# A change to a kernel

A Trainium2 kernel in raw Bass. Each change is traced through the code before it is run; then its result is given, and at the end why.

## The inputs

From the reference program:

~~~python
D_MODEL = 1024
BATCH = 1
SEQ = 256
DEPTH = 2
CHUNK = 64
EPS = 1e-6
GM_WIDTH = 1024
GM_GROUPS = 4
GM_BLOCK = 128
MLA_HEADS = 8
MLA_NOPE = 128
MLA_ROPE = 64
MLA_VDIM = 128
MLA_QK_DIM = MLA_NOPE + MLA_ROPE
MLA_Q_RANK = 384
MLA_KV_RANK = 256
MLA_WIDTH = MLA_HEADS * MLA_VDIM
ROPE_THETA = 10000.0
Q_BLOCK = 128
LRU_WIDTH = 1280
LRU_BLOCKS = 16
LRU_BW = LRU_WIDTH // LRU_BLOCKS
LRU_C = 8.0
CONV_W = 4
IN_SIZES = (GM_WIDTH, GM_WIDTH, GM_WIDTH, MLA_Q_RANK, MLA_KV_RANK, MLA_ROPE, MLA_WIDTH,
            LRU_WIDTH, LRU_WIDTH, D_MODEL, D_MODEL, D_MODEL)
N_IN = sum(IN_SIZES)
N_A = DEPTH // 2
N_B = DEPTH - N_A
POOL_WINDOWS = (2, 4, 8, 16)
POOL_GROUP = D_MODEL // len(POOL_WINDOWS)
N_HEADS = 16
HEAD_DIM = 64
N_KV_GROUPS = 4
HEADS_PER_GROUP = N_HEADS // N_KV_GROUPS
CMP_STRIDE = 16
CMP_LEN = 2 * CMP_STRIDE
CMP_HIDDEN = 128
SLC_BLOCK = 64
N_SELECT = 16
WINDOW = 512
Q_BLOCK_2 = 64
N_BRANCH = 3
ROPE_THETA_2 = 500000.0
ROT_DIM = HEAD_DIM // 4
D_FF = 2816
def setup_inputs(seed=0):
    out = dict(first_inputs(seed))
    for name, value in second_inputs(seed + 1).items():
        if name != "x":
            out[name + "_2"] = value
    return out
def setup_inputs(seed=0):
    import zlib
    import numpy as np
    out = dict(_drawn_inputs(seed))
    spreads = {}
    factors = {'gm_ln_g': 4.464,
     'gm_ln_b': 4.127,
     'gm_bs': 3.979,
     'mla_q_norm_g': 8.0,
     'mla_kv_norm_g': 8.0,
     'lru_b_a': 42.332,
     'lru_b_x': 24.612,
     'norm_kv_2': 8.0,
     'cmp_pos_k_2': 8.0,
     'cmp_pos_v_2': 4.129,
     'ffn_conv_b_2': 4.882,
     'norm_ple_2': 8.0}
    for name, (base, spread) in spreads.items():
        noise = np.random.default_rng([zlib.crc32(name.encode()), seed]).standard_normal(out[name].shape)
        drawn = base * np.exp(spread * noise) if base else spread * noise
        out[name] = __import__('jax').numpy.asarray(drawn.astype(out[name].dtype))
    for name, factor in factors.items():
        out[name] = (out[name] * factor).astype(out[name].dtype)
    return out
~~~

## The kernel

This version passes the check below. Parts that the changes do not touch are left out, as marked.

~~~python
import math
from collections import defaultdict
from contextlib import ExitStack
import numpy as np
import concourse.bass as bass
from concourse import mybir
F32 = mybir.dt.float32
F32R = mybir.dt.float32r
I32 = mybir.dt.int32
ACT = mybir.ActivationFunctionType
ALU = mybir.AluOpType
AX = mybir.AxisListType
P = 128
D = 1024
TOK = 256
# ... lines 16 to 86 left out
for _name, _n in (("ident", P), ("eps", 1), ("ones", P), ("swap1", P), ("swap2", P), ("cos1", TOK), ("sin1", TOK),
# ... lines 88 to 92 left out
def shape_constants():
# ... lines 94 to 107 left out
    put("swap2", s)
# ... lines 109 to 120 left out
    put("cmo1", np.where(e <= q + P, 0.0, -1e30))
    put("cmo0", np.where(e <= q, 0.0, -1e30))
    put("eps", EPS)
    d = np.arange(P) % 64
    inv2 = (np.float32(500000.0) ** (-np.arange(0, 16, 2, dtype=np.float32) / np.float32(16))).astype(np.float32)
    f = np.zeros((P, 4), np.float32)
    f[:, 0] = np.where(d < 16, inv2[d % 8], 0.0)
    f[:, 1] = np.where(d < 8, -1.0, np.where(d < 16, 1.0, 0.0))
    put("freq", f)
    t = np.arange(TOK)
    pools = []
    for win in (2, 4, 8, 16):
        a = ((t[:, None] <= t[None, :]) & (t[:, None] > t[None, :] - win)) / np.minimum(t[None, :] + 1, win)
        a = (a - np.eye(TOK)).astype(np.float32)
        pools += [a[0:P, 0:TOK], a[P:TOK, P:TOK]]
    return np.concatenate([c] + pools, axis=1)
LAYER_ROWS = (("pre", KT), ("qn", 3), ("kvn", 2), ("cw", CONV1 * LT), ("cb", LT),
              ("ba", LT), ("bx", LT), ("lam", LT))
ROW = {}
_at = 0
for _name, _n in LAYER_ROWS:
# ... lines 142 to 153 stand in the diff
        self.eng, self.name = eng, name
        self.n = defaultdict(int)
    def value(self, key, more=0):
        return self.n[key] + more
    def given(self, key, k=1):
        self.n[key] += k
        return k
    def taken(self, key, k=1):
        self.n[key] += k
        return self.n[key]
    def bank(self, ring, j=0):
        return (self.n[ring] + j) % 4 + (0 if ring == "J" else 4)
    def turn(self, ring, j=0):
        return (self.n[ring] + j) // 4 + 1
    def go(self, key, k):
        self.n[key] += k
def program(nc, slots, ins, out):
    ctx = ExitStack()
    with ctx:
        def sb(name, shape, dt=F32):
            return ctx.enter_context(nc.sbuf_tensor(name, shape, dt))
# ... lines 175 to 197 left out
        sink = sb("sink", [P, 1])
# ... lines 199 to 203 left out
        o = overlay(
# ... lines 205 to 210 left out
            [kb(20), ("S1", [P, HEADS, TOK], F32), ("S0", [P, HEADS, P], F32), ("p0T", [P, HEADS, P], F32),
# ... lines 212 to 229 left out
            [kb(17), ("ident_r", [P, P], F32R), ("causal_r", [P, P], F32R), ("rtmp", [P, 2, TOK], F32),
# ... lines 231 to 239 left out
        ps = [ctx.enter_context(nc.psum_tensor(f"bank{b}", [P, 512], F32)) for b in range(8)]
        sems = {n: ctx.enter_context(nc.semaphore(n)) for n in (
            [f"raw_full{b}" for b in range(RING)] + ["hi_done", "w_split", "w_begun"]
            + [f"full{b}" for b in range(8)] + [f"free{b}" for b in range(8)]
            + ["const_in", "const_first", "x_in0", "x_in1", "post_in", "final_in", "rows_zero", "rows_in", "rows_first", "par_ready", "x_part", "sq_part",
               "sq_bias", "root", "inverse", "diag_ready",  "mean_sq",
               "h_hi_done", "h_ready", "act_part", "dve_step", "act_step", "conv_ready", "cq_raw", "cq_f", "c_hi_done",
# ... lines 247 to 254 left out
        full, free = ([sems[f"{k}{b}"] for b in range(8)] for k in ("full", "free"))
# ... lines 256 to 258 left out
        S1, S0, p0T, p1T, zb, yb_hi, yb_lo = (o[k] for k in ("S1", "S0", "p0T", "p1T", "zb", "yb_hi", "yb_lo"))
# ... lines 260 to 275 left out
        ident_r, causal_r, h2_hi, h2_lo, gtT = (o[k] for k in ("ident_r", "causal_r", "h2_hi", "h2_lo", "gtT"))
# ... lines 277 to 480 left out
        def _(pe):
# ... lines 482 to 496 left out
            def features(j, job, cols, act, k0=0, start=True, stop=True, ready=None, tiles=KT,
# ... lines 498 to 501 left out
                banks = [w.bank("J", job + t) for t in range(len(cols))]
                if start:
                    for t, bank in enumerate(banks):
                        pe.wait_ge(free[bank], w.turn("J", job + t))
# ... lines 506 to 519 left out
            def queries(j, job):
                slot = w.n["S"] + j
                for half, n in ((0, 2), (1, 1)):
                    banks = [w.bank("J", job + 2 * half + t) for t in range(n)]
                    for t, bank in enumerate(banks):
                        pe.wait_ge(free[bank], w.turn("J", job + 2 * half + t))
# ... lines 526 to 533 left out
            def tokens(j, job, act, k0=0, start=True, stop=True, ready=None, tiles=KT):
                slot = w.n["S"] + j
                k_tiles, n = SLOTS[slot]
                banks = [w.bank("J", job + t) for t in range(TT)]
                if start:
                    for t, bank in enumerate(banks):
                        pe.wait_ge(free[bank], w.turn("J", job + t))
# ... lines 541 to 562 left out
            def filled(ins, b):
                ins.then_inc(sems[f"full{b}"], 1)
                w.go("K", 1)
# ... lines 566 to 579 left out
            def transposes(blocks):
# ... lines 581 to 583 left out
                filled(mm, b)
            def keys_values(j, job, act):
# ... lines 586 to 588 left out
                for t in range(4):
                    bank = w.bank("J", job + t)
                    pe.wait_ge(free[bank], w.turn("J", job + t))
# ... lines 592 to 595 left out
                for t in range(TT):
                    bank = w.bank("J", job + 4 + t)
                    pe.wait_ge(free[bank], w.turn("J", job + 4 + t))
# ... lines 599 to 607 left out
            for l in range(L):
# ... lines 609 to 622 left out
                for job, t0, n in ((6, 0, 3), (7, 3, 2)):
                    b = w.bank("J", job)
                    pe.wait_ge(free[b], w.turn("J", job))
# ... lines 626 to 631 left out
                for t in range(LT):
                    rep, o_ = t // 5, t % 5
                    near = [(n, i_) for n, (oo, i_) in enumerate(PAIRS) if oo == o_]
                    for g in range(2):
# ... lines 636 to 639 left out
                        filled(mm, b)
                b = side()
                pe.wait_ge(free[w.bank("J", 5)], w.turn("J", 5) + 1)
                filled(pe.matmul(acc(b), c["swap1"], kr[:, :], start=True, stop=True), b)
# ... lines 644 to 650 left out
                for j in range(4):
                    b = side()
                    pe.wait_ge(free[w.bank("J", 3 * j - 10)], w.turn("J", 3 * j - 10) + 1)
                    filled(pe.matmul(acc(b), c["swap1"], qr[:, j, :], start=True, stop=True), b)
# ... lines 655 to 659 left out
                for j in range(4):
# ... lines 661 to 666 left out
                    filled(mm, b)
                for j in range(2):
# ... lines 669 to 674 left out
                    filled(mm, b)
# ... lines 676 to 682 left out
                for j in range(2):
                    transposes([S0[:, 4 * j + n, :] for n in range(4)])
                pe.wait_ge(sems["p_ready"], w.taken("p_ready"))
                def turn_pair(j):
                    transposes([S1[:, 2 * j + n, k * P:(k + 1) * P] for n in range(2) for k in range(TT)])
                def pv(j, behind):
                    pe.wait_ge(free[w.bank("K", -behind)], w.turn("K", -behind) + 1)
                    for n in range(2):
# ... lines 691 to 697 left out
                        filled(mm, b)
# ... lines 699 to 723 left out
                for t in range(KT):
# ... lines 725 to 728 left out
                    filled(mm, b)
# ... lines 730 to 792 left out
                mm.then_inc(sems[f"full{bank}"], 1)
            w.go("J", 4)
            def ffn(l):
                if l:
                    ple_product(1)
                turn_x()
                for i in range(FT // 2):
                    features(0, 0, TWO, h, ready="h_ready")
                    features(1, 2, TWO, h)
                    w.go("S", 2), w.go("J", 4)
                w.go("f_ready", FT)
                for n in range(2):
                    for j, (k, tiles) in enumerate(DOWN):
                        tokens(j, 2 * n, (y2_hi, y2_lo), k0=k, start=j == 0, stop=j == 5,
                               ready=None if n else "f_ready", tiles=FT)
                    w.go("S", 6)
                w.go("J", 4)
                turn_x()
                wide_square("ple", h, "h_ready")
            ffn(0)
            k0 = w.n["K"]
# ... lines 814 to 820 stand in the diff
            b = job("bias")
            for n in range(2):
                for k in range(16):
                    mm = pe.matmul(ps[b][:, n:1 + n], w1[:, n, k, :],
                                   par[:, ROW2["posv" if n else "posk"] + k:ROW2["posv" if n else "posk"] + k + 1],
                                   start=(k == 0), stop=(k == 15))
            filled(mm, b)
            assert w.n["K"] == k0 + NSA_AT["norm0"]
            turn_x()
            for j in range(4):
                features(j, 2 * j, TWO, h, ready=None if j else "h_ready")
            pe.wait_ge(sems["cc_ready"], w.taken("cc_ready"))
            b = job("hidden")
            for n in range(2):
                for k in range(16):
                    mm = pe.matmul(ps[b][:, 64 * n:64 * n + 60].rearrange("p (g n) -> p g n", g=4), w1[:, n, k, :],
                                   cc[:, n, :, 2 * k:2 * k + 225:16], start=(k == 0), stop=(k == 15))
            filled(mm, b)
            for u in range(2):
                b = job(f"keys{u}")
                for f in range(2):
                    pe.wait_ge(free[w.bank("J", 4 + 2 * u + f)], w.turn("J", 4 + 2 * u + f) + 1)
                    mm = pe.matmul(ps[b][:, f * TOK:(f + 1) * TOK], c["swap2"], kr2[:, 2 * u + f, :], start=True, stop=True)
                filled(mm, b)
# ... lines 845 to 847 left out
            h2 = (h2_hi, h2_lo)
            pe.wait_ge(sems["h2_ready"], KT)
            features(0, 0, [plain(0, 48)], h2, width=48)
            gate_job = w.n["J"]
            w.go("S", 1), w.go("J", 1)
            pe.wait_ge(sems["ge_ready"], w.taken("ge_ready"))
            b = job("kc")
            filled(pe.matmul(ps[b][:, 0:60], w2[:, 0, :], ge[:, 2, :], start=True, stop=True), b)
            b = job("vc")
            for g in range(NG):
                mm = pe.matmul(ps[b][0:NCMP, g * HD:(g + 1) * HD], ge[:, 3, g * NCMP:(g + 1) * NCMP], w2[:, 1, 0:HD],
                               start=True, stop=True)
            filled(mm, b)
            def query(g):
                features(g, 2 * g, TWO, h2)
            def swap(g):
                b = job(f"swap{g}")
                for f in range(2):
                    pe.wait_ge(free[w.bank("J", 2 * g + f)], w.turn("J", 2 * g + f) + 1)
                    mm = pe.matmul(ps[b][:, f * TOK:(f + 1) * TOK], c["swap2"], q2[:, 2 * g + f, :], start=True, stop=True)
                filled(mm, b)
# ... lines 869 to 887 stand in the diff
                    b = job(f"X{g}.{n}")
                    emptied(f"S{g}.{n}")
                    transposes_at(b, [T1[:, r, n, a, k * P:(k + 1) * P] for a in range(2) for k in range(TT)])
                for u in range(2):
                    b = job(f"X{g}.{4 + u}")
                    emptied(f"S{g}.{4 + u}")
                    transposes_at(b, [T0[:, r, 2 * u + n, a, :] for n in range(2) for a in range(2)])
            def transposes_at(b, blocks):
                for n, src in enumerate(blocks):
                    mm = pe.transpose(ps[b][:, n * P:(n + 1) * P], src, c["ident"])
                filled(mm, b)
            def values2(g):
                for qt, jobs in ((1, range(4)), (0, range(4, 6))):
                    b = job(f"V{g}.{qt}")
                    for n in jobs:
                        emptied(f"X{g}.{n}")
                    for n in range(4):
                        for a in range(2):
                            o_ = ps[b][:, (a * 4 + n) * HD:(a * 4 + n + 1) * HD]
                            for k in range(qt + 1):
                                pt = t0T[:, n, a, :] if qt == 0 else t1T[:, n, 2 * a + k, :]
# ... lines 909 to 915 stand in the diff
                              start=True, stop=False)
# ... lines 917 to 933 stand in the diff
                        if k == KT - 1:
                            mm.then_inc(sems[f"full{bank}"], 1)
            query(0)
            b = job("gates")
            pe.wait_ge(free[gate_job % 4], gate_job // 4 + 2)
            for t in range(TT):
                mm = pe.transpose(ps[b][:, 48 * t:48 * t + 48], gtT[0:48, t * P:(t + 1) * P], c["ident"][0:48, 0:48])
            filled(mm, b)
            b = job("kc_swap")
            emptied("kc")
            filled(pe.matmul(ps[b][:, 0:60], c["swap2"], kcd[:, 0:60], start=True, stop=True), b)
            query(1)
            swap(0)
            query(2)
            swap(1)
# ... lines 949 to 958 stand in the diff
            for qt in range(TT):
                for t in range(KT):
                    at = (qt * NH + 2 * t) * 16
                    mm = pe.matmul(ps[b][:, at:at + 32].rearrange("p (a k) -> p a k", a=2), q2[:, t, qt * P:(qt + 1) * P],
# ... lines 963 to 989 stand in the diff
        @block.scalar
        def _(act):
            w = Walk(act, "act")
            def hi(j, half, ahead=2):
                slot = w.n["S"] + j + ahead
                if slot < len(SLOTS):
                    piece, b, size = piece_of(slot, half)
                    act.wait_ge(sems[f"raw_full{b}"], landed(piece))
                    act.copy(w_hi[b][:, 0:size], raw[b][:, 0:size]).then_inc(sems["hi_done"], 1)
            def evac(ring, j, dst, func=None, scale=1.0, bias=0.0, width=TOK, rows_=P, src=None):
                b = w.bank(ring, j)
                act.wait_ge(full[b], w.turn(ring, j))
                ins_ = act.activation(dst, ps[b][0:rows_, 0:width] if src is None else src(ps[b]),
                                      func or ACT.Identity, bias=bias, scale=scale)
                ins_.then_inc(free[w.bank(ring, j)], 1)
            def first_of(ring, j, dst, func, bias=0.0, scale=1.0):
                b = w.bank(ring, j)
                act.wait_ge(full[b], w.turn(ring, j))
                act.activation(dst, acc(b), func, bias=bias, scale=scale)\
                    .then_inc(sems["act_part"], w.given("act_part"))
            def square(n, t, src):
# ... lines 1011 to 1046 left out
            act.copy(sink[:, :], c["ident"][:, 0:1])
# ... lines 1048 to 1065 left out
            for l in range(L):
                if l:
                    split_h(lambda k: vec(l, "pre", k))
                for i in range(5):
                    if l == 0 and i == 1:
                        w.go("K", 3)
                        act.wait_ge(sems["decay_part"], w.taken("decay_part"))
                        act.activation(dt1[:, 1, :, :], dt1[:, 0, :, :], ACT.Exp)\
# ... lines 1074 to 1083 left out
                job = 0
                for j, nt in enumerate((2, 1, 2)):
                    for n in range(2):
                        hi(j, n)
                    for n in range(nt):
                        b = w.bank("J", job)
                        act.wait_ge(full[b], w.turn("J", job))
                        act.activation(m[:, job, :], acc(b), ACT.Square).then_inc(sems["cq_raw"], w.given("cq_raw"))
                        evac("J", job, cqv[:, job, :])
                        job += 1
# ... lines 1094 to 1099 left out
                for t in range(LT):
                    if t == 2:
                        for k, n in enumerate((QR, KVR)):
                            b = w.bank("J", 6 + k)
                            act.wait_ge(full[b], w.turn("J", 6 + k))
                            act.activation(hf[:, k, :], acc(b), ACT.Sqrt, bias=c["eps"], scale=1.0 / n)\
# ... lines 1106 to 1139 left out
                for first, S, col in ((True, S0, 8), (False, S1, 0)):
                    act.wait_ge(sems["s_ready"], w.taken("s_ready"))
                    for hd in range(HEADS):
                        ins_ = act.activation(S[:, hd, :], S[:, hd, :], ACT.Exp, bias=sm[:, 1, col + hd:col + hd + 1],
# ... lines 1144 to 1319 left out
            def at(name):
                return NSA_AT[name] - (w.n["K"] - k0)
            w.go("K", 1)
            split_h(lambda k: col(ROW2["kv"] + k), keep=True)
            act.copy(ident_r[:, :], c["ident"])
            act.copy(causal_r[:, :], c["causal1"][:, P:TOK]).then_inc(sems["masks_r"], 1)
# ... lines 1326 to 1346 left out
                        evac("J", 2 * j + n, kr2[:, 2 * (j - 2) + n, :])
                    else:
                        evac("J", 2 * j + n, vsw[:, n, j - 4, :])
                if j == 1:
                    act.drain().then_inc(sems["cc_ready"], w.given("cc_ready"))
                if j in (1, 2):
                    split_h2(range(4 * j - 4, 4 * j))
                if j == 3:
                    act.wait_ge(sems["gelu_ask"], w.taken("gelu_ask"))
                    act.activation(ge[:, 2:4, :], ge[:, 2:4, :], ACT.Tanh, scale=math.sqrt(2 / math.pi))\
                        .then_inc(sems["gelu_done"], w.given("gelu_done"))
            w.go("S", 6), w.go("J", 12)
            hi(0, 0)
            hi(0, 1)
            evac("J", 0, gtT[0:48, :], ACT.Sigmoid, rows_=48)
            w.go("S", 1), w.go("J", 1)
            evac("K", at("kc"), kcd[:, 0:60], width=60)
            b = w.bank("K", at("vc"))
            act.wait_ge(full[b], w.turn("K", at("vc")))
            act.wait_ge(sems["nsa_zero"], 1)
            for n in range(4):
# ... lines 1368 to 1381 stand in the diff
                            dst, src, e = T1[:, r, i, a, :], ps[b][:, a * TOK:(a + 1) * TOK], 8 + 2 * i + a
# ... lines 1383 to 1422 stand in the diff
            w.go("K", len(NSA_JOBS) - 5)
            ffn(1)
        @block.vector
        def _(dve):
            w = Walk(dve, "dve")
            def lo(j, half, ahead=2):
                slot = w.n["S"] + j + ahead
                if slot < len(SLOTS):
                    piece, b, size = piece_of(slot, half)
                    dve.wait_ge(sems["hi_done"], piece + 1)
                    dve.tensor_tensor(w_lo[b][:, 0:size], raw[b][:, 0:size], w_hi[b][:, 0:size].bitcast(F32),
                                      ALU.subtract).then_inc(sems["w_split"], 1)
            def bias(t, order=QUARTERS):
                dve.wait_ge(sems["sq_part"], w.value("sq_part", order.index((0, t)) + 1))
                dve.tensor_scalar(st[:, 4 + t:5 + t], st[:, 2 * t:2 * t + 1], 1.0 / D, EPS, ALU.mult, ALU.add)\
                    .then_inc(sems["sq_bias"], w.given("sq_bias"))
            def inverse(t):
                dve.wait_ge(sems["root"], w.taken("root"))
                dve.reciprocal(st[:, 8 + t:9 + t], st[:, 6 + t:7 + t]).then_inc(sems["inverse"], w.given("inverse"))
                dve.wait_ge(sems["inverse"], w.value("inverse"))
            def diagonal(t):
# ... lines 1444 to 1463 left out
                        dve.sem_inc(free[w.bank("K", k)], 1)
# ... lines 1465 to 1548 left out
            for l in range(L):
# ... lines 1550 to 1626 left out
                for j in range(4):
                    b = w.bank("K", j)
                    dve.wait_ge(full[b], w.turn("K", j))
                    ins_ = dve.scalar_tensor_tensor(S1[:, 2 * j:2 * j + 2, :],
                                                    ps[b][:, :].rearrange("p (a n) -> p a n", a=2), attn_scale,
                                                    c["mask1"].unsqueeze(1).to_broadcast([P, 2, TOK]), ALU.mult, ALU.add)
                    ins_.then_inc(free[w.bank("K", j)], 1)
                for j in range(2):
                    b = w.bank("K", 4 + j)
                    dve.wait_ge(full[b], w.turn("K", 4 + j))
                    ins_ = dve.scalar_tensor_tensor(S0[:, 4 * j:4 * j + 4, :],
                                                    ps[b][:, :].rearrange("p (a n) -> p a n", a=4), attn_scale,
                                                    c["mask0"].unsqueeze(1).to_broadcast([P, 4, P]), ALU.mult, ALU.add)
# ... lines 1640 to 1643 left out
                for S, col in ((S0, 8), (S1, 0)):
# ... lines 1645 to 1649 left out
                for S, col, n in ((S0, 8, P), (S1, 0, TOK)):
# ... lines 1651 to 1654 left out
                    dve.tensor_tensor(S[:, :, :], S[:, :, :],
                                             sm[:, 3, col:col + 8].unsqueeze(2).to_broadcast([P, 8, n]), ALU.mult)\
# ... lines 1657 to 1736 left out
                def ya_tile(t):
# ... lines 1738 to 1740 left out
                    ins_ = dve.tensor_tensor(hf[:, t % 2, :].rearrange("p (a n) -> p a n", a=2),
                                             acc(b).rearrange("p (a n) -> p a n", a=2),
                                             bs[:, t * GM_GROUPS // KT, :].unsqueeze(1).to_broadcast([P, 2, P]), ALU.add)
# ... lines 1744 to 1776 left out
                    dve.tensor_tensor(m[:, t, :], G[:, t, :], three_d(b), ALU.mult).then_inc(free[w.bank("J", k)], 1)
# ... lines 1778 to 1868 left out
            for g in range(4):
                b = w.bank("J", g)
                dve.wait_ge(full[b], w.turn("J", g))
                dve.tensor_tensor(pt[:, :, g * SW:(g + 1) * SW], ps[b][:, :].rearrange("p (t n) -> p t n", t=TT),
                                  scale_b[:, g * SW:(g + 1) * SW].unsqueeze(1).to_broadcast([P, TT, SW]), ALU.mult)\
# ... lines 1874 to 1940 left out
            def at(name):
                return NSA_AT[name] - (w.n["K"] - nsa0)
# ... lines 1943 to 1948 left out
            dve.tensor_copy(pb[:, :], ps[b][:, 0:2]).then_inc(free[w.bank("K", at("bias"))], 1)
# ... lines 1950 to 2016 left out
            def rotate2(name, t, two=2):
                b = w.bank("K", at(name))
                dve.wait_ge(full[b], w.turn("K", at(name)))
                cos_, sin_ = (v[:, :].unsqueeze(1).to_broadcast([P, 2, TOK]) for v in (cos2, sin2))
# ... lines 2021 to 2041 left out
            w.go("S", 1), w.go("J", 1)
            dve.memset(kcz[:, :, :, :], 0.0)
            b = w.bank("K", at("gates"))
            dve.wait_ge(full[b], w.turn("K", at("gates")))
            dve.tensor_copy(gt[:, :, :].rearrange("p t n -> p (t n)"), ps[b][:, 0:96])\
                .then_inc(free[w.bank("K", at("gates"))], 1)
            ends = slice(31, TOK, 16)
            e_cos, e_sin = (t_[:, ends].unsqueeze(1).to_broadcast([P, NG, NCMP]) for t_ in (cos2, sin2))
            kc3 = kcd[:, 0:60].rearrange("p (g n) -> p g n", g=NG)
            kt3 = rtmp[:, 0, 0:60].rearrange("p (g n) -> p g n", g=NG)
            b = w.bank("K", at("kc_swap"))
            dve.wait_ge(full[b], w.turn("K", at("kc_swap")))
            dve.tensor_tensor(kt3, acc(b, 60).rearrange("p (g n) -> p g n", g=NG), e_sin, ALU.mult)\
                .then_inc(free[w.bank("K", at("kc_swap"))], 1)
            dve.wait_ge(free[w.bank("K", at("kc_swap"))], w.turn("K", at("kc_swap")) + 1)
            settle(dve.tensor_tensor(kc3, kc3, e_cos, ALU.mult))
            settle(dve.tensor_tensor(kc3, kc3, kt3, ALU.add))
            for par_ in range(2):
                half = slice(64 * par_, 64 * par_ + 64)
                ins_ = dve.tensor_copy(kcz[half, par_, :, 0:NCMP], kcd[half, 0:60].rearrange("p (g n) -> p g n", g=NG))
            ins_.then_inc(sems["vc_ready"], w.given("vc_ready"))
# ... lines 2063 to 2073 stand in the diff
                        dst, src = nm[:, r, 4 * (i - 4):4 * (i - 4) + 4], ps[b][:, :].rearrange("p (a k) -> p a k", a=4)
                    dve.tensor_reduce(dst, src, AX.X, ALU.max, negate=True).then_inc(sems["t_max"], w.given("t_max"))
# ... lines 2076 to 2088 stand in the diff
                           else t0T[:, 0:2, :, :].rearrange("p a b n -> p (a b n)"))
                    dve.tensor_copy(dst, ps[b][:, :]).then_inc(free[w.bank("K", at(f"X{g}.{n}"))], 1)
            def weigh2(g):
                r = g % 2
                for qt in (1, 0):
                    b = w.bank("K", at(f"V{g}.{qt}"))
                    dve.wait_ge(full[b], w.turn("K", at(f"V{g}.{qt}")))
                    dve.wait_ge(sems["o_ready"], w.value("o_ready"))
                    dve.tensor_tensor(otmp[:, :, :].rearrange("p a (n d) -> p a n d", n=4),
                                      ps[b][:, :].rearrange("p (a n d) -> p a n d", a=2, n=4),
                                      rg[:, r, 8 * qt:8 * qt + 8].rearrange("p (n a) -> p a n", a=2).unsqueeze(3)
                                      .to_broadcast([P, 2, 4, HD]), ALU.mult).then_inc(free[w.bank("K", at(f"V{g}.{qt}"))], 1)
                    dve.wait_ge(free[w.bank("K", at(f"V{g}.{qt}"))], w.turn("K", at(f"V{g}.{qt}")) + 1)
# ... lines 2102 to 2129 stand in the diff
                              two_masks[0], ALU.add).then_inc(free[w.bank("K", at("cs"))], 1)
            dve.wait_ge(free[w.bank("K", at("cs"))], w.turn("K", at("cs")) + 1)
# ... lines 2132 to 2139 stand in the diff
            settle(dve.tensor_scalar(cm[:, :], cm[:, :], 1e-30, None, ALU.max))
            settle(dve.reciprocal(cm[:, :], cm[:, :]))
            two = cm[:, :].rearrange("p (t h) -> p t h", t=TT)
# ... lines 2143 to 2168 stand in the diff
                add_x_bank(n, t, u)
            diagonals()
            w.go("S", 4), w.go("J", 4)
            w.go("K", len(NSA_JOBS) - 5)
            ffn(1)
            dve.wait_ge(sems["final_in"], 16)
            for t in range(TT):
                inverse(t)
                dve.scalar_tensor_tensor(m_t[:, t, :], x[:, t, :], st[:, 8 + t:9 + t], final_b[:, :], ALU.mult, ALU.mult)\
                    .then_inc(sems["out_ready"], 1)
INPUTS = ['x', 'pre_norm_g', 'w_in', 'gm_ln_g', 'gm_ln_b', 'gm_ws', 'gm_bs', 'mla_q_norm_g', 'mla_w_uq', 'mla_kv_norm_g', 'mla_w_ukv', 'lru_conv_w', 'lru_conv_b', 'lru_w_a', 'lru_b_a', 'lru_w_x', 'lru_b_x', 'lru_lambda', 'w_proj_a', 'w_proj_b', 'w_proj_c', 'w_out', 'post_norm_g', 'p_2', 'positions_2', 'norm_mix_2', 'pool_w_2', 'pool_scale_2', 'norm_kv_2', 'w_kv_2', 'cmp_pos_k_2', 'cmp_w1_k_2', 'cmp_w2_k_2', 'cmp_pos_v_2', 'cmp_w1_v_2', 'cmp_w2_v_2', 'w_in_b_2', 'w_out_b_2', 'norm_ffn_2', 'ffn_up_2', 'ffn_conv_2', 'ffn_conv_b_2', 'ffn_down_2', 'norm_ple_2', 'ple_gate_2', 'ple_proj_2', 'norm_final_2']
def kernel(**inputs):
    import numpy as _np
    import concourse.bacc as _bacc
    from concourse import mybir as _mybir
    from concourse.bass_utils import run_bass_kernel_spmd as _run
    nc = _bacc.Bacc("TRN2", target_bir_lowering=False, num_devices=1)
    arrays, ins = {}, {}
    for name in INPUTS:
        a = _np.ascontiguousarray(inputs[name])
        arrays[f"in_{name}"] = a
        ins[name] = nc.dram_tensor(f"in_{name}", a.shape, _mybir.dt.from_np(a.dtype), kind="ExternalInput").ap()
    a = shape_constants()
    arrays["in_shape_constants"] = a
    ins["shape_constants"] = nc.dram_tensor("in_shape_constants", a.shape, _mybir.dt.float32, kind="ExternalInput").ap()
# ... lines 2194 to 2197 left out
~~~

## The check

Each version is built for the chip and then run in the instruction-level simulator with its race detector on. The run must end, and the outputs must be finite and agree with the reference within bounds. A version can fail by a data race, a semaphore race, a deadlock, NaN or inf, wrong values, a read of memory that it has not written, or a refusal by the build. The simulator fills memory that was never written with NaN and refuses most reads of bytes that still belong to an earlier tile.

## Change 1, to the kernel above

~~~diff
--- before.py
+++ after.py
@@ -142,12 +142,14 @@
     ROW[_name] = _at
     _at += _n
 NSA_JOBS = (["bias"] + [f"norm{u}" for u in range(KT // 2)] + ["hidden", "keys0", "keys1", "kc", "vc", "gates", "kc_swap", "swap0", "swap1"]
-            + [f"S0.{i}" for i in range(6)] + ["swap2"] + [f"S1.{i}" for i in range(6)] + ["swap3", "cs"]
-            + [f"X0.{i}" for i in range(6)] + ["V0.1", "V0.0"] + [f"S2.{i}" for i in range(6)] + ["ct0", "ct1", "C0"]
-            + [f"X1.{i}" for i in range(6)] + ["V1.1", "V1.0"] + [f"S3.{i}" for i in range(6)] + ["C1"]
-            + [f"X2.{i}" for i in range(6)] + ["V2.1", "V2.0", "C2"]
-            + [f"X3.{i}" for i in range(6)] + ["V3.1", "V3.0", "C3"])
+            + [f"S0.{i}" for i in range(6)] + ["swap2"] + [f"S1.{i}" for i in range(6)]
+            + [f"X0.{i}" for i in range(6)] + ["swap3", "V0.1", "V0.0", "cs", "ct0", "ct1"]
+            + [f"X1.{i}" for i in range(6)] + ["V1.1", "V1.0", "C0"]
+            + [f"X2.{i}" for i in range(6)] + ["V2.1", "V2.0"] + [f"X3.{i}" for i in range(6)]
+            + ["C2", "V3.1", "V3.0", "C3"])
 NSA_AT = {name: n for n, name in enumerate(NSA_JOBS)}
+LATE_SCORES = {f"S{g}.{i}": 6 * (g - 2) + i for g in (2, 3) for i in range(6)}
+LATE_SCORES["C1"] = 12
 KV_ORDER = (0, 1, 2, 4, 3, 5)
 class Walk:
     def __init__(self, eng, name):
@@ -814,7 +816,21 @@
             def job(name):
                 assert w.n["K"] == k0 + NSA_AT[name], name
                 return side()
+            def score_job(name):
+                if name not in LATE_SCORES:
+                    return job(name)
+                b = w.bank("J", LATE_SCORES[name])
+                pe.wait_ge(free[b], w.turn("J", LATE_SCORES[name]))
+                return b
+            def scored(name, mm, b):
+                mm.then_inc(sems[f"full{b}"], 1)
+                if name not in LATE_SCORES:
+                    w.go("K", 1)
             def emptied(name):
+                if name in LATE_SCORES:
+                    b = w.bank("J", LATE_SCORES[name])
+                    pe.wait_ge(free[b], w.turn("J", LATE_SCORES[name]) + 1)
+                    return
                 n = k0 + NSA_AT[name]
                 pe.wait_ge(free[n % 4 + 4], n // 4 + 2)
             pe.wait_ge(sems["nsa_in"], 96)
@@ -869,19 +885,20 @@
             def scores2(g):
                 pe.wait_ge(sems["q2_ready"], g + 1)
                 for n in range(4):
-                    b = job(f"S{g}.{n}")
+                    b = score_job(f"S{g}.{n}")
                     pe.matmul(ps[b][:, :], q2[:, 2 * g + n // 2, P:TOK],
                               kz[:, n % 2, g, :, :].rearrange("p a k -> p (a k)"), start=True, stop=False)
-                    filled(pe.matmul(ps[b][:, :].rearrange("p (a k) -> p a k", a=2)[:, :, P:TOK], ident_r[:, :],
-                                     causal_r[:, :].unsqueeze(1).to_broadcast([P, 2, P]), start=False, stop=True), b)
+                    scored(f"S{g}.{n}", pe.matmul(
+                        ps[b][:, :].rearrange("p (a k) -> p a k", a=2)[:, :, P:TOK], ident_r[:, :],
+                        causal_r[:, :].unsqueeze(1).to_broadcast([P, 2, P]), start=False, stop=True), b)
                 for u in range(2):
-                    b = job(f"S{g}.{4 + u}")
+                    b = score_job(f"S{g}.{4 + u}")
                     pe.matmul(ps[b][:, :].rearrange("p (a k) -> p a k", a=4), ident_r[:, :],
                               causal_r[:, :].unsqueeze(1).to_broadcast([P, 4, P]), start=True, stop=False)
                     for n in range(2):
                         mm = pe.matmul(ps[b][:, n * TOK:(n + 1) * TOK].rearrange("p (a k) -> p a k", a=2),
                                        q2[:, 2 * g + u, 0:P], kz[:, n, g, :, 0:P], start=False, stop=n == 1)
-                    filled(mm, b)
+                    scored(f"S{g}.{4 + u}", mm, b)
             def turn2(g):
                 r = g % 2
                 for n in range(4):
@@ -909,7 +926,7 @@
                                 mm = pe.matmul(o_, pt, vsw[:, k, a, g * HD:(g + 1) * HD], start=k == 0, stop=k == qt)
                     filled(mm, b)
             def combine2(g):
-                b = job(f"C{g}")
+                b = score_job(f"C{g}")
                 pe.wait_ge(sems["o_ready"], 2 * g + 2)
                 for u in range(2):
                     pe.matmul(ps[b][:, u * TOK:(u + 1) * TOK], vcz[:, g, u * P:(u + 1) * P], tcT[:, g, :],
@@ -917,17 +934,16 @@
                     for qt in range(TT):
                         mm = pe.matmul(ps[b][:, u * TOK + qt * P:u * TOK + (qt + 1) * P],
                                        om[:, g % 2, qt, u * P:(u + 1) * P], c["ident"], start=False, stop=qt == 1)
-                filled(mm, b)
+                scored(f"C{g}", mm, b)
             def project2(g):
-                if g == 0:
-                    for bank in range(4):
-                        pe.wait_ge(free[w.bank("J", bank)], w.turn("J", bank))
                 pe.wait_ge(sems["o_split"], g + 1)
                 for half in range(2):
                     k = 2 * g + half
                     b = half_ready(w.n["S"] + g, half)
                     for u, (n, t) in enumerate(QUARTERS):
                         bank = w.bank("J", u)
+                        if k == 0:
+                            pe.wait_ge(free[bank], w.turn("J", u))
                         cols = slice(n * 512, (n + 1) * 512)
                         mm = three(ps[bank][:, :], h_hi[:, k, t * P:(t + 1) * P], h_lo[:, k, t * P:(t + 1) * P],
                                    w_hi[b][:, cols], w_lo[b][:, cols], k == 0, k == KT - 1, u == 0)
@@ -949,10 +965,12 @@
             pe.wait_ge(sems["masks_r"], 1)
             pe.wait_ge(sems["k2_ready"], w.taken("k2_ready"))
             scores2(0)
-            query(3)
             swap(2)
             scores2(1)
+            query(3)
+            turn2(0)
             swap(3)
+            values2(0)
             b = job("cs")
             pe.wait_ge(sems["vc_ready"], w.taken("vc_ready"))
             pe.wait_ge(sems["q2_ready"], 4)
@@ -963,27 +981,28 @@
                                    kcz[:, :, t // 2, :], start=True, stop=True)
             filled(mm, b)
             w.go("S", 4), w.go("J", 8)
-            turn2(0)
-            values2(0)
             scores2(2)
             pe.wait_ge(sems["tc_done"], 1)
             for i in range(2):
                 transposes_at(job(f"ct{i}"), [TcP[:, qt, 4 * g:4 * g + 4, :].rearrange("p n k -> p (n k)")
                                               for g in (2 * i, 2 * i + 1) for qt in range(TT)])
+            turn2(1)
+            values2(1)
             emptied("vc")
             emptied("ct0")
             emptied("ct1")
             combine2(0)
-            project2(0)
-            turn2(1)
-            values2(1)
             scores2(3)
             combine2(1)
-            project2(1)
-            for g in (2, 3):
-                turn2(g)
-                values2(g)
-                combine2(g)
+            turn2(2)
+            values2(2)
+            turn2(3)
+            combine2(2)
+            values2(3)
+            w.go("J", 13)
+            project2(0)
+            combine2(3)
+            for g in (1, 2, 3):
                 project2(g)
             w.go("S", 4), w.go("J", 4)
             ffn(1)
@@ -1368,14 +1387,17 @@
                 ins_ = act.activation(vcz[32 * n:32 * n + NCMP, :, HD * n:HD * n + HD],
                                       ps[b][0:NCMP, 0:256].rearrange("p (g d) -> p g d", g=NG), ACT.Identity)
             ins_.then_inc(free[w.bank("K", at("vc"))], 1)
+            def score_ring(name):
+                return ("J", LATE_SCORES[name]) if name in LATE_SCORES else ("K", at(name))
             def query(i):
                 for n in range(2):
-                    hi(i, n)
+                    if i < 2:
+                        hi(i, n)
                     evac("J", 2 * i + n, q2[:, 2 * i + n, :], scale=SCALE2)
             def exps2(g):
                 r = g % 2
                 for i in range(6):
-                    b = w.bank("K", at(f"S{g}.{i}"))
+                    b = w.bank(*score_ring(f"S{g}.{i}"))
                     act.wait_ge(sems["t_max"], w.taken("t_max"))
                     for a in range(2 if i < 4 else 4):
                         if i < 4:
@@ -1383,40 +1405,44 @@
                         else:
                             dst, src, e = T0[:, r, 2 * (i - 4) + a // 2, a % 2, :], ps[b][:, a * P:(a + 1) * P], 4 * (i - 4) + a
                         ins_ = act.activation(dst, src, ACT.Exp, bias=nm[:, r, e:e + 1], accum_out=sums[:, r, e:e + 1])
-                    ins_.then_inc(free[w.bank("K", at(f"S{g}.{i}"))], 1)
+                    ins_.then_inc(free[b], 1)
             def turned2(g):
-                for n in (1, 3):
+                for n in (2, 3):
                     evac("K", at(f"X{g}.{n}"), t1T[:, n, :, :].rearrange("p b n -> p (b n)"), width=512)
                 evac("K", at(f"X{g}.5"), t0T[:, 2:4, :, :].rearrange("p a b n -> p (a b n)"), width=512)
             def high_o(g):
-                b = w.bank("K", at(f"C{g}"))
-                act.wait_ge(full[b], w.turn("K", at(f"C{g}")))
+                ring = score_ring(f"C{g}")
+                b = w.bank(*ring)
+                act.wait_ge(full[b], w.turn(*ring))
                 act.copy(h_hi[:, 2 * g:2 * g + 2, :].rearrange("p a n -> p (a n)"), ps[b][:, :])\
                     .then_inc(sems["o_hi_done"], w.given("o_hi_done"))
             for i in range(3):
                 query(i)
+            act.activation(sink[:, :], c["eps"], ACT.Exp)
             exps2(0)
+            exps2(1)
             query(3)
-            exps2(1)
+            turned2(0)
+            for j in (2, 3):
+                hi(j, 0), hi(j, 1)
             act.wait_ge(sems["tc_ready"], 1)
             act.activation(Tc[:, :, :, :], Tc[:, :, :, :], ACT.Exp).then_inc(sems["tc_exp"], 1)
             w.go("S", 4), w.go("J", 8)
-            turned2(0)
             exps2(2)
             for i in range(2):
                 evac("K", at(f"ct{i}"), tcT[:, 2 * i:2 * i + 2, :].rearrange("p a n -> p (a n)"), width=512)
+            turned2(1)
             high_o(0)
-            turned2(1)
             exps2(3)
-            hi(0, 0), hi(0, 1)
             high_o(1)
             turned2(2)
-            hi(1, 0), hi(1, 1)
+            turned2(3)
             high_o(2)
-            turned2(3)
-            hi(2, 0), hi(2, 1)
+            w.go("J", 13)
+            hi(0, 0), hi(0, 1)
             high_o(3)
-            hi(3, 0), hi(3, 1)
+            for j in (1, 2, 3):
+                hi(j, 0), hi(j, 1)
             for u, (n, t) in enumerate(QUARTERS):
                 square_bank(n, t, u)
             w.go("S", 4), w.go("J", 4)
@@ -2063,11 +2089,14 @@
             def rope(g):
                 rotate2(f"swap{g}", q2[:, 2 * g:2 * g + 2, :]).then_inc(sems["q2_ready"], w.given("q2_ready"))
                 dve.wait_ge(sems["q2_ready"], w.value("q2_ready"))
-            def maxima(g):
+            def score_ring(name):
+                return ("J", LATE_SCORES[name]) if name in LATE_SCORES else ("K", at(name))
+            def maxima(g, which=range(6)):
                 r = g % 2
-                for i in range(6):
-                    b = w.bank("K", at(f"S{g}.{i}"))
-                    dve.wait_ge(full[b], w.turn("K", at(f"S{g}.{i}")))
+                for i in which:
+                    ring = score_ring(f"S{g}.{i}")
+                    b = w.bank(*ring)
+                    dve.wait_ge(full[b], w.turn(*ring))
                     if i < 4:
                         dst, src = nm[:, r, 8 + 2 * i:10 + 2 * i], ps[b][:, :].rearrange("p (a k) -> p a k", a=2)
                     else:
@@ -2076,13 +2105,14 @@
             def weights2(g):
                 r = g % 2
                 for i in range(6):
-                    dve.wait_ge(free[w.bank("K", at(f"S{g}.{i}"))], w.turn("K", at(f"S{g}.{i}")) + 1)
+                    ring = score_ring(f"S{g}.{i}")
+                    dve.wait_ge(free[w.bank(*ring)], w.turn(*ring) + 1)
                 settle(dve.reciprocal(rg[:, r, :], sums[:, r, :]))
                 four = rg[:, r, :].rearrange("p (t n a) -> p t n a", t=2, n=4)
                 settle(dve.tensor_tensor(four, four, gt[:, :, 12 * g:12 * g + 12]
                                          .rearrange("p t (n a) -> p t n a", a=3)[:, :, :, 1:3], ALU.mult))
             def turned2(g):
-                for n in (0, 2, 4):
+                for n in (0, 1, 4):
                     b = w.bank("K", at(f"X{g}.{n}"))
                     dve.wait_ge(full[b], w.turn("K", at(f"X{g}.{n}")))
                     dst = (t1T[:, n, :, :].rearrange("p b n -> p (b n)") if n < 4
@@ -2102,28 +2132,29 @@
                     dve.tensor_tensor(om[:, r, qt, :], otmp[:, 0, :], otmp[:, 1, :], ALU.add)\
                         .then_inc(sems["o_ready"], w.given("o_ready"))
             def low_o(g):
-                b = w.bank("K", at(f"C{g}"))
-                dve.wait_ge(full[b], w.turn("K", at(f"C{g}")))
+                ring = score_ring(f"C{g}")
+                b = w.bank(*ring)
+                dve.wait_ge(full[b], w.turn(*ring))
                 dve.wait_ge(sems["o_hi_done"], w.taken("o_hi_done"))
                 dve.tensor_tensor(flat(h_lo[:, 2 * g:2 * g + 2, :]), ps[b][:, :],
                                   flat(h_hi[:, 2 * g:2 * g + 2, :]).bitcast(F32), ALU.subtract)\
-                    .then_inc(free[w.bank("K", at(f"C{g}"))], 1)
-                dve.wait_ge(free[w.bank("K", at(f"C{g}"))], w.turn("K", at(f"C{g}")) + 1)
+                    .then_inc(free[b], 1)
+                dve.wait_ge(free[b], w.turn(*ring) + 1)
                 dve.sem_inc(sems["o_split"], 1)
             two_masks = [cst[:, CONST[k][0]:CONST[k][0] + 32].rearrange("p (t k) -> p t k", t=2).unsqueeze(2)
                          .to_broadcast([P, TT, NH, 16]) for k in ("cmo0", "cmp0")]
             tc32 = Tc[:, :, :, :].rearrange("p t h k -> p (t h) k")
             lo(0, 0), lo(0, 1)
+            rope(0)
             lo(1, 0), lo(1, 1)
-            rope(0)
-            lo(2, 0), lo(2, 1)
             rope(1)
             maxima(0)
-            lo(3, 0), lo(3, 1)
             rope(2)
             maxima(1)
+            turned2(0)
             rope(3)
             weights2(0)
+            weigh2(0)
             b = w.bank("K", at("cs"))
             dve.wait_ge(full[b], w.turn("K", at("cs")))
             dve.tensor_tensor(Tc[:, :, :, :], ps[b][:, :].rearrange("p (t h k) -> p t h k", t=TT, h=NH),
@@ -2132,8 +2163,10 @@
             settle(dve.tensor_reduce(cm[:, :], tc32, AX.X, ALU.max))
             dve.tensor_tensor(tc32, tc32, cm[:, :].unsqueeze(2).to_broadcast([P, 32, 16]), ALU.subtract)\
                 .then_inc(sems["tc_ready"], 1)
+            for j in (2, 3):
+                lo(j, 0), lo(j, 1)
             w.go("S", 4), w.go("J", 8)
-            turned2(0)
+            maxima(2, range(2))
             dve.wait_ge(sems["tc_exp"], 1)
             settle(dve.tensor_tensor(Tc[:, :, :, :], Tc[:, :, :, :], two_masks[1], ALU.mult))
             settle(dve.tensor_reduce(cm[:, :], tc32, AX.X, ALU.add))
@@ -2143,26 +2176,25 @@
             settle(dve.tensor_tensor(two, two, gt[:, :, 0:48:3], ALU.mult))
             dve.tensor_tensor(TcP[:, :, :, 0:16].rearrange("p t h k -> p (t h) k"), tc32,
                               cm[:, :].unsqueeze(2).to_broadcast([P, 32, 16]), ALU.mult).then_inc(sems["tc_done"], 1)
-            weigh2(0)
-            maxima(2)
+            maxima(2, range(2, 6))
+            turned2(1)
             weights2(1)
-            low_o(0)
-            turned2(1)
             weigh2(1)
             maxima(3)
-            lo(0, 0), lo(0, 1)
+            low_o(0)
+            turned2(2)
             weights2(2)
             low_o(1)
-            turned2(2)
             weigh2(2)
-            lo(1, 0), lo(1, 1)
+            turned2(3)
             weights2(3)
             low_o(2)
-            turned2(3)
             weigh2(3)
-            lo(2, 0), lo(2, 1)
+            w.go("J", 13)
+            lo(0, 0), lo(0, 1)
             low_o(3)
-            lo(3, 0), lo(3, 1)
+            for j in (1, 2, 3):
+                lo(j, 0), lo(j, 1)
             for u, (n, t) in enumerate(QUARTERS):
                 if u == 2:
                     biases()
~~~

### Trace

1. Hunks in order.
- `NSA_JOBS` is reordered and loses S2.*, S3.* and C1 (13 jobs). `LATE_SCORES` gives those J offsets 0 to 12.
- PE gains `score_job`, `scored` and a J branch in `emptied`.
- `scores2` and `combine2` use them. `project2` waits per bank at k == 0.
- PE order changes, with `w.go("J", 13)` before `project2(0)`.
- ACT: `hi` only for i < 2 in `query`, `score_ring`, X.1 swapped for X.2, a `sink` Exp, a new order, and J+13.
- DVE: `score_ring`, partial `maxima`, X.1 taken over, moved `lo` calls, and J+13.

2. Does PE issue K jobs in the order of the list? Indices: gates 10, kc_swap 11, swap0 12, swap1 13, S0 14-19, swap2 20, S1 21-26, X0 27-32, swap3 33, V0 34-35, cs 36, ct 37-38, X1 39-44, V1 45-46, C0 47, X2 48-53, V2 54-55, X3 56-61, C2 62, V3 63-64, C3 65. PE runs scores2(0), swap(2), scores2(1), query(3), turn2(0), swap(3), values2(0), cs, scores2(2) on J, ct, turn2(1), values2(1), C0, scores2(3) and C1 on J, turn2(2), values2(2), turn2(3), C2, values2(3), project2(0), C3. It matches, so `job`'s assertion holds. The length is 66, and `len(NSA_JOBS) - 5` follows on ACT and DVE.

3. Are J offsets read at one base by all three engines? Each does `w.go("J", 8)` before its first S2 access: PE before scores2(2), ACT before exps2(2), DVE before `maxima(2, range(2))`. The +13 comes after C1 and after the last S3 access everywhere: PE's turn2(3) and combine2(1) precede it, ACT's exps2(3) and high_o(1) do, and DVE's weights2(3) and low_o(1) do. Each J job has one full increment (`scored`) and one free increment (exps2's last activation, or `low_o` for C1), so the counts balance.

4. `project2` waits per bank. With base B, u = 0..3 uses jobs B+13..B+16, whose predecessors are B+9..B+12 (S3.3, S3.4, S3.5, C1). `pe.wait_ge(free[bank], w.turn("J", u))` runs in half 0 before the `start` product of each bank. The banks are covered, C1's by low_o(1).

5. Deadlock in the first stretch? Job n needs n-4 freed. S0.3 (17) needs swap1, and rope(1) precedes maxima(0). S0.4 needs exps of S0.0, which need only t_max. swap2 (20) needs S0.2. S1.3 (24) needs swap2, freed by rope(2), which sits before maxima(1). S1.4 needs exps of S1.0, and exps2(1) now directly follows exps2(0). X0.4 (31) needs X0.0, X0.5 (32) needs X0.1, both DVE; swap3 (33) needs X0.2 from ACT, whose turned2(0) follows query(3), which PE issued earlier. rope(3) follows turned2(0) on DVE. No cycle appears.

6. Weights: query(2) uses slot S+2, converted by hi(0)/lo(0); query(3) uses S+3, converted by hi(1)/lo(1). lo(1) now sits after rope(0), which needs swap(0), issued before query(2). Slots S+4 and S+5 come from hi(2), hi(3), placed before `tc_exp`; DVE's matching `lo` sits after `tc_ready` and before the `tc_exp` wait. ACT reaches those `hi` calls without needing `tc_ready`, so they do not cross.

7. Middle stretch. `maxima(2, range(2))` needs S2.0 and S2.1, placed on J behind query(2)'s evacuations. PE's S2.4 then needs exps of S2.0, which ACT reaches after `tc_exp`; DVE has already sent `tc_ready` and two t_max. ct0 waits `tc_done`, sent before `maxima(2, range(2, 6))`. X1.2 (41) needs ct0 evacuated after exps2(2), fed by that second part. C0 (47) needs X1.4 from DVE. S3 needs only exps2(3), after high_o(0), which does not need low_o. X2.3 (51) needs low_o(0), after maxima(3), which PE feeds first.

8. Last stretch. X3.2 (58) needs V2.1 from weigh2(2), preceded by low_o(1), whose C1 is issued before turn2(2). C2 (62) needs X3.2, freed by ACT's turned2(3) before high_o(2). V3.0 (64) needs X3.4 from DVE. ACT's hi(0) may need project2(0) finished with its ring buffers; project2(0) needs o_split 1 and the J banks, all earlier. C3 (65) needs X3.5 and o_ready 8, and weigh2(3) precedes DVE's lo(0). It ends.

9. Buffer reuse. T1[:,0] rewritten by exps2(2): its t_max follows S2.0's full, issued on PE after turn2(0); the Trainium skill says matmuls start and complete in program order. T1[:,1] likewise has scores2(3) after turn2(1). nm and sums: weights2(0) and weights2(1) wait for all six score banks and settle before maxima(2) and maxima(3). t1T: X3 fulls follow values2(2) on PE. om[:,0]: V2.1 follows combine2(0); om[:,1]: V3.1 follows combine2(1). rg[:,0] is rewritten after weigh2(0), whose final add follows a wait on the multiply's own free increment.

10. Bank conflicts: ACT reads a score bank only after the DVE maximum's `t_max`, and `low_o` reads after `o_hi_done`. X.1 belongs to DVE on one side and left ACT's tuple; X.2 moved the other way. Each bank has one evacuator.

11. The new `act.activation(sink[:, :], c["eps"], ACT.Exp)` has shapes [P,1] to [P,1], reads a loaded constant and writes a buffer otherwise written only by ACT in the printed lines. Operands are legal.

12. Overlays. exps2(1) may now write T1[:,1] and T0[:,1] while query(3) reads h2_hi/h2_lo; turned2(0) now precedes cs's read of kcz, and weigh2(0) may write while cs reads it. The overlay lines that would place these are left out, so a shared byte can be neither shown nor excluded.

13. Later users: ffn takes banks through `w.bank`/`w.turn`, and the gate job had already left J off a multiple of 4, so the 13 shift needs no alignment in printed lines.

14. Weighing: no printed line gives a cycle, a miscount or an unordered access. The riskiest new access is a score group in the J banks just before the projection, closed by `pe.wait_ge(free[bank], w.turn("J", u))` with low_o(1)'s increment. The residual risk is a hidden overlay race. The forecast is that it will pass.

Verdict before the run: it passes the check (chance of passing: 82 in 100).

### Result

The version passed the check. It also gave the right result on a Trainium2 chip.

## Why change 1 passed

A near version deadlocked:

~~~text
DeadlockException: Deadlock detected!
simulate(): machine quiescent with 18 timeline(s) still parked — deadlock:
  core 0 I-10792: parked on SemWait { wait: SyncWait { sync_type: semaphore, id: 123, ant_name: Some("free6"), wait_mode: sem_ge_imm, wait_value: Some(47), wait_reg: None }, receive_overhead_ns: 12 }
  core 0 I-1153: parked on SemWait { wait: SyncWait { sync_type: semaphore, id: 136, ant_name: Some("sq_part"), wait_mode: sem_ge_imm, wait_value: Some(36), wait_reg: None }, receive_overhead_ns: 8 }
[cut]
~~~

From that version to this one:

~~~diff
--- before.py
+++ after.py
@@ -145,9 +145,10 @@
             + [f"S0.{i}" for i in range(6)] + ["swap2"] + [f"S1.{i}" for i in range(6)]
             + [f"X0.{i}" for i in range(6)] + ["swap3", "V0.1", "V0.0", "cs", "ct0", "ct1"]
-            + [f"X1.{i}" for i in range(6)] + ["V1.1", "V1.0", "C0", "C1"]
+            + [f"X1.{i}" for i in range(6)] + ["V1.1", "V1.0", "C0"]
             + [f"X2.{i}" for i in range(6)] + ["V2.1", "V2.0"] + [f"X3.{i}" for i in range(6)]
             + ["C2", "V3.1", "V3.0", "C3"])
 NSA_AT = {name: n for n, name in enumerate(NSA_JOBS)}
 LATE_SCORES = {f"S{g}.{i}": 6 * (g - 2) + i for g in (2, 3) for i in range(6)}
+LATE_SCORES["C1"] = 12
 KV_ORDER = (0, 1, 2, 4, 3, 5)
 class Walk:
@@ -926,5 +927,5 @@
                     filled(mm, b)
             def combine2(g):
-                b = job(f"C{g}")
+                b = score_job(f"C{g}")
                 pe.wait_ge(sems["o_ready"], 2 * g + 2)
                 for u in range(2):
@@ -934,5 +935,5 @@
                         mm = pe.matmul(ps[b][:, u * TOK + qt * P:u * TOK + (qt + 1) * P],
                                        om[:, g % 2, qt, u * P:(u + 1) * P], c["ident"], start=False, stop=qt == 1)
-                filled(mm, b)
+                scored(f"C{g}", mm, b)
             def project2(g):
                 pe.wait_ge(sems["o_split"], g + 1)
@@ -999,5 +1000,5 @@
             combine2(2)
             values2(3)
-            w.go("J", 12)
+            w.go("J", 13)
             project2(0)
             combine2(3)
@@ -1411,6 +1412,7 @@
                 evac("K", at(f"X{g}.5"), t0T[:, 2:4, :, :].rearrange("p a b n -> p (a b n)"), width=512)
             def high_o(g):
-                b = w.bank("K", at(f"C{g}"))
-                act.wait_ge(full[b], w.turn("K", at(f"C{g}")))
+                ring = score_ring(f"C{g}")
+                b = w.bank(*ring)
+                act.wait_ge(full[b], w.turn(*ring))
                 act.copy(h_hi[:, 2 * g:2 * g + 2, :].rearrange("p a n -> p (a n)"), ps[b][:, :])\
                     .then_inc(sems["o_hi_done"], w.given("o_hi_done"))
@@ -1437,5 +1439,5 @@
             turned2(3)
             high_o(2)
-            w.go("J", 12)
+            w.go("J", 13)
             hi(0, 0), hi(0, 1)
             high_o(3)
@@ -2131,11 +2133,12 @@
                         .then_inc(sems["o_ready"], w.given("o_ready"))
             def low_o(g):
-                b = w.bank("K", at(f"C{g}"))
-                dve.wait_ge(full[b], w.turn("K", at(f"C{g}")))
+                ring = score_ring(f"C{g}")
+                b = w.bank(*ring)
+                dve.wait_ge(full[b], w.turn(*ring))
                 dve.wait_ge(sems["o_hi_done"], w.taken("o_hi_done"))
                 dve.tensor_tensor(flat(h_lo[:, 2 * g:2 * g + 2, :]), ps[b][:, :],
                                   flat(h_hi[:, 2 * g:2 * g + 2, :]).bitcast(F32), ALU.subtract)\
-                    .then_inc(free[w.bank("K", at(f"C{g}"))], 1)
-                dve.wait_ge(free[w.bank("K", at(f"C{g}"))], w.turn("K", at(f"C{g}")) + 1)
+                    .then_inc(free[b], 1)
+                dve.wait_ge(free[b], w.turn(*ring) + 1)
                 dve.sem_inc(sems["o_split"], 1)
             two_masks = [cst[:, CONST[k][0]:CONST[k][0] + 32].rearrange("p (t k) -> p t k", t=2).unsqueeze(2)
@@ -2188,5 +2191,5 @@
             low_o(2)
             weigh2(3)
-            w.go("J", 12)
+            w.go("J", 13)
             lo(0, 0), lo(0, 1)
             low_o(3)
~~~

The tightest place is the X2 stretch, where the vector queue takes `low_o(1)` only after `turned2(2)`. The case is decided by a rule in the code: K job n waits until job n-4 is freed, and each queue takes its waits in order.

In the near version C1 is K job 48, so X2.0 to X2.5 are 49 to 54. X2.3, job 52, needs C1 freed. Only `low_o(1)` frees it, behind `turned2(2)`, which waits for X2.4. The tensor queue reaches X2.4 only after X2.3, so the two queues wait on each other.

The message fits: `free6` at 47 gives K count 186 from `bank` and `turn`, if it is that ring wait. It is then likely X2.3's, but `k0` is not printed and the message names no job.

Here `LATE_SCORES["C1"] = 12` moves C1 to J. X2.3 becomes job 51 and needs C0 (47), which `low_o(0)` frees before `turned2(2)`. In the K ring X2.4 (52) needs only X2.0 (48), and its own `emptied` wait on S2.4 is met by `exps2(2)`. C1 itself needs S3.2's bank, freed by `exps2(3)` before `high_o(1)`. Its bank is next taken by `project2(0)` at u = 3, after `low_o(1)`. All three `w.go("J", 13)` calls count it.

The trace in hindsight. The forecast was right. Step 7 decided it with "X2.3 (51) needs low_o(0)", and step 8 placed `low_o(1)` before V2.1's release. The near version's cycle sits at exactly that place.

Step 7 is false in "S3 needs only exps2(3)": S3.0 to S3.3 (J offsets 6 to 9) follow S2.2 to S2.5 (2 to 5), freed by `exps2(2)`. Only S3.4 and S3.5 follow S3.0 and S3.1. The order still holds, because `exps2(2)` comes earlier on the same queue.

Steps 12 and 13 rested on left-out overlay lines and the unprinted J base. The simulator pass found no overlay race on its run. The chip run gave right results but proves no absence of races.

To carry over. When a job moves within or out of a shared bank ring, recompute which earlier job each later one displaces, and check that its release precedes, on the releasing queue, every wait for work issued behind that later job.
